# A change to a kernel

A Trainium2 kernel in Tile. Each change is traced through the code before it is run; then its result is given, and at the end why.

## The inputs

From the reference program:

~~~python
D_MODEL = 1024
BATCH = 1
SEQ = 512
DEPTH = 1
HEAD_DIM = 64
SWA_HEADS = 8
SWA_KV_HEADS = 2
SWA_GROUP = SWA_HEADS // SWA_KV_HEADS
WINDOW = 128
DIFF_HEADS = 4
DIFF_VDIM = 2 * HEAD_DIM
BLOCK = 128
D_FF = 2816
CONV_WIDTH = 3
RMS_EPS = 1e-6
NEG_INF = -1e30
SWA_Q = SWA_HEADS * HEAD_DIM
SWA_KV = SWA_KV_HEADS * HEAD_DIM
DIFF_QK = DIFF_HEADS * 2 * HEAD_DIM
DIFF_V = DIFF_HEADS * DIFF_VDIM
IN_COLS = SWA_Q + 2 * SWA_KV + 2 * DIFF_QK + DIFF_V + 2 * D_MODEL
kernel_name = "hybrid_swa_sink_diffattn_alibi_convffn_adaln"
_drawn_inputs = setup_inputs
def setup_inputs(seed: int = 0) -> dict:
    key = jax.random.key(seed)
    ks = jax.random.split(key, 20)
    nrm = lambda k, shape, s: jax.random.normal(k, shape, jnp.float32) * s
    D = D_MODEL
    return {
        "x": nrm(ks[0], (BATCH, SEQ, D), 1.0),
        "c": nrm(ks[1], (BATCH, D), 1.0),
        "w_ada": nrm(ks[2], (DEPTH, D, 6 * D), 0.5 * D ** -0.5),
        "b_ada": nrm(ks[3], (DEPTH, 6 * D), 0.02),
        "norm1_g": 1.0 + nrm(ks[4], (DEPTH, D), 0.02),
        "w_in": nrm(ks[5], (DEPTH, D, IN_COLS), D ** -0.5),
        "swa_sinks": nrm(ks[6], (DEPTH, SWA_HEADS), 1.0),
        "diff_lambda": nrm(ks[7], (DEPTH, 4, HEAD_DIM), 0.1),
        "diff_subln_g": 1.0 + nrm(ks[8], (DEPTH, DIFF_VDIM), 0.02),
        "w_branch_swa": nrm(ks[9], (DEPTH, SWA_Q, D), SWA_Q ** -0.5),
        "w_branch_diff": nrm(ks[10], (DEPTH, DIFF_V, D), DIFF_V ** -0.5),
        "w_out": nrm(ks[11], (DEPTH, D, D), D ** -0.5),
        "norm2_g": 1.0 + nrm(ks[12], (DEPTH, D), 0.02),
        "w_up": nrm(ks[13], (DEPTH, D, 2 * D_FF), D ** -0.5),
        "conv_w": nrm(ks[14], (DEPTH, CONV_WIDTH, D_FF), CONV_WIDTH ** -0.5),
        "conv_b": nrm(ks[15], (DEPTH, D_FF), 0.02),
        "w_down": nrm(ks[16], (DEPTH, D_FF, D), D_FF ** -0.5),
        "final_g": 1.0 + nrm(ks[17], (D,), 0.02),
    }
def setup_inputs(seed=0):
    import zlib
    import numpy as np
    out = dict(_drawn_inputs(seed))
    spreads = {}
    factors = {'norm1_g': 8.0,
     'swa_sinks': 100.505,
     'diff_lambda': 3.973,
     'diff_subln_g': 27.309,
     'norm2_g': 8.0,
     'conv_b': 22.233,
     'final_g': 24.826}
    for name, (base, spread) in spreads.items():
        noise = np.random.default_rng([zlib.crc32(name.encode()), seed]).standard_normal(out[name].shape)
        drawn = base * np.exp(spread * noise) if base else spread * noise
        out[name] = __import__('jax').numpy.asarray(drawn.astype(out[name].dtype))
    for name, factor in factors.items():
        out[name] = (out[name] * factor).astype(out[name].dtype)
    return out
~~~

## The kernel

This version passes the check below. Parts that the changes do not touch are left out, as marked.

~~~python
from contextlib import ExitStack
import concourse.bass as bass
import concourse.tile as tile
from concourse import mybir
from concourse.masks import make_identity
from concourse._compat import with_exitstack
F32 = mybir.dt.float32
F32R = mybir.dt.float32r
AF = mybir.ActivationFunctionType
ALU = mybir.AluOpType
PSUM = bass.MemoryType.PSUM
P = 128
D = 1024
S = 512
KT = D // P
NT = S // P
DFF = 2816
FT = DFF // P
EPS = 1e-6
NEG = -1e30
LAM_INIT = 0.2
SWA_PAIRS = 4
# ... lines 23 to 28 stand in the diff
COL_QD = 768
COL_KD = 1280
COL_VD = 1792
COL_GA = 2304
COL_GD = 3328
@with_exitstack
def kernel_body(
    ctx: ExitStack,
    tc: tile.TileContext,
    x: bass.AP,
    c: bass.AP,
    w_ada: bass.AP,
    b_ada: bass.AP,
    norm1_g: bass.AP,
    w_in: bass.AP,
    swa_sinks: bass.AP,
    diff_lambda: bass.AP,
    diff_subln_g: bass.AP,
    w_branch_swa: bass.AP,
    w_branch_diff: bass.AP,
    w_out: bass.AP,
    norm2_g: bass.AP,
    w_up: bass.AP,
    conv_w: bass.AP,
    conv_b: bass.AP,
    w_down: bass.AP,
    final_g: bass.AP,
    out: bass.AP,
):
    nc = tc.nc
    xd, wada, win, wout, wup, wdown = x[0], w_ada[0], w_in[0], w_out[0], w_up[0], w_down[0]
    wba, wbd, od = w_branch_swa[0], w_branch_diff[0], out[0]
    def pool(name, bufs=1, space=None, stack=ctx):
        kw = {} if space is None else {"space": space}
        return stack.enter_context(tc.tile_pool(name=name, bufs=bufs, reuse_waits="tile", **kw))
    cpool = pool("const")
    big = pool("big")
    wp = pool("w")
    ps = pool("ps", space=PSUM)
    def bank(tag, bufs, shape, name, dt=F32):
        return ps.tile(shape, dt, tag=tag, bufs=bufs, name=name)
    def fbank(name):
        return bank("f", 2, [P, S], name)
    def sbank(name, shape=(P, S)):
        return bank("s", 3, list(shape), name)
    def tbank(name, shape=(P, S)):
        return bank("t", 2, list(shape), name)
    def vbank(name):
        return bank("v", 1, [P, S], name)
    def raw_tile(shape, name):
        return wp.tile(shape, F32, tag="raw", bufs=4, name=name)
    def split_pair(raw, shape, name):
        hi = wp.tile(shape, F32R, tag="whi", bufs=WB, name=name + "_h")
        lo = wp.tile(shape, F32R, tag="wlo", bufs=WB, name=name + "_l")
        split(hi, lo, raw)
        return hi, lo
    def split(hi, lo, src):
        nc.scalar.copy(hi, src)
        nc.vector.tensor_sub(lo, src, hi.bitcast(F32))
    def mm3(o, lh, ll, rh, rl, start, stop):
        nc.tensor.matmul(o, lh, rh, start=start, stop=False)
        nc.tensor.matmul(o, lh, rl, start=False, stop=False)
        nc.tensor.matmul(o, ll, rh, start=False, stop=stop)
    def mm3_rows(groups):
        for a, b, start, stop in ((0, 0, True, False), (0, 1, False, False), (1, 0, False, True)):
            for o, lhs, rhs in groups:
                nc.tensor.matmul(o, lhs[a], rhs[b], start=start, stop=stop)
    ident = cpool.tile([P, P], F32, name="ident")
    make_identity(nc, ident)
    ones = cpool.tile([P, P], F32, name="ones")
    nc.gpsimd.memset(ones, 1.0)
    warm = cpool.tile([P, 1], F32, name="warm")
    nc.vector.memset(warm, 0.0)
    nc.scalar.activation(warm, warm, AF.Exp)
    onesr = cpool.tile([P, P], F32R, name="onesr")
    nc.vector.tensor_copy(onesr, ones)
# ... lines 105 to 110 left out
    dsw = cpool.tile([P, 256], F32, name="dsw")
    nc.gpsimd.iota(dsw, [[1, 256]], base=-128, channel_multiplier=-1, allow_small_or_imprecise_dtypes=True)
    nc.gpsimd.affine_select(dsw, dsw, [[-1, 256]], ALU.is_ge, NEG, base=128, channel_multiplier=1)
    nc.gpsimd.affine_select(dsw, dsw, [[1, 256]], ALU.is_gt, NEG, base=0, channel_multiplier=-1)
    ddf = cpool.tile([P, 512], F32, name="ddf")
    nc.gpsimd.iota(ddf, [[1, 512]], base=-384, channel_multiplier=-1, allow_small_or_imprecise_dtypes=True)
    nc.gpsimd.affine_select(ddf, ddf, [[-1, 512]], ALU.is_ge, NEG, base=384, channel_multiplier=1)
# ... lines 118 to 121 left out
    nc.scalar.dma_start(rows[0:16, :], b_ada[0, 0 : 2 * D].rearrange("(a p) -> a p", p=P))
# ... lines 123 to 125 left out
    sink = cpool.tile([P, 8], F32, name="sink")
    lamv = cpool.tile([P, 4, 64], F32, name="lamv")
    pc8 = tbank("pc8", (P, 8))
    nc.tensor.transpose(pc8, crow8, ident[:8, :8])
    def rstd_start(ssq, n, d, wpool, plus=None):
        ms = wpool.tile([P, n], F32, tag="rs_a", bufs=3, name="ms")
        if plus is None:
            nc.vector.tensor_scalar(ms, ssq, 1.0 / d, EPS, ALU.mult, ALU.add)
        else:
            nc.vector.scalar_tensor_tensor(ms, ssq, 1.0 / d, plus, ALU.mult, ALU.add)
# ... lines 136 to 138 left out
    def rstd_end(dst, ms, r0, n, wpool):
        t = wpool.tile([P, n], F32, tag="rs_b", bufs=3, name="rt")
        if n == 1:
            nc.vector.scalar_tensor_tensor(t, r0, r0, ms, ALU.mult, ALU.mult)
# ... lines 143 to 145 left out
        nc.vector.scalar_tensor_tensor(dst, t, -3.0, r0, ALU.add, ALU.mult)
    def rstd_m2(dst, ssq, n, d, wpool, plus=None):
        rstd_end(dst, *rstd_start(ssq, n, d, wpool, plus), n, wpool)
    hTh = big.tile([P, KT, S], F32R, tag="hTh", name="hTh")
    hTl = big.tile([P, KT, S], F32R, tag="hTl", name="hTl")
    p1 = ExitStack()
    pp = pool("p1", stack=p1)
    xn = pp.tile([P, NT, D], F32, name="xn")
    groups = ((0,), (1,), (2, 3), (4, 5), (6, 7))
    adaw, w0 = {}, {}
    def load_ada(g):
        k, m = g[0], len(g)
        aw = pp.tile([P, 2, KT, m * P], F32, tag="adaw", bufs=2, name=f"adaw{k}")
        for j, base in ((0, D), (1, 0)):
# ... lines 160 to 164 left out
    for t in range(NT):
        nc.sync.dma_start(xn[:, t], xd[t * P : (t + 1) * P, :])
    for g in groups:
        if g[0]:
            load_ada(g)
        for k in g:
            r = raw_tile([P, 768], f"w0_{k}")
            nc.sync.dma_start(r, win[k * P : (k + 1) * P, 0:768])
            w0[k] = r
    nc.sync.dma_start(sink, swa_sinks[0].partition_broadcast(P))
# ... lines 175 to 179 left out
    acc6 = [fbank("a0"), fbank("a1"), sbank("a2"), sbank("a3"), sbank("a4"), vbank("a5")]
    man = ExitStack()
    man.enter_context(tc.manual_schedule(engines={nc.vector.engine, nc.scalar.engine, nc.tensor.engine}))
    cs = cpool.tile([P, 8], F32, name="cs")
    nc.scalar.activation(cs, pc8, AF.Exp, scale=-1.0)
    nc.vector.tensor_scalar_add(cs, cs, 1.0)
# ... lines 186 to 195 left out
    ac, mods, wts = {}, {}, {}
    def ac_ops(gi, lo, hi):
        g = groups[gi]
        if lo == 0:
            ac[gi] = [pp.tile([P, 2, len(g) * P], F32, tag=f"ac{b}", bufs=2, name=f"ac{gi}_{b}") for b in range(2)]
# ... lines 201 to 209 left out
    def modulate(gi):
        for i, k in enumerate(groups[gi]):
            pa = tbank(f"pa{k}", (P, 2))
            for j in range(2):
                nc.tensor.matmul(
                    pa[:, j : j + 1], ac[gi][0][:, j, i * P : (i + 1) * P], ones[:, 0:1], start=True, stop=True
                )
            m = pp.tile([P, 2], F32, tag="mod", bufs=3, name=f"mod{k}")
            nc.vector.scalar_tensor_tensor(
                m[:, 0:1], pa[:, 0:1], bsc1[:, k : k + 1], n1g[:, k : k + 1], ALU.add, ALU.mult
# ... lines 220 to 222 left out
    def w0_views(k):
        wh, wl = wts[k]
        return [
            a.rearrange(f, **n)
            for a, f, n in (
                (w0[k][:, 0:512], "p (a i d) -> p i a d", dict(a=2, i=4)),
                (wh[:, 0:512], "p (i a d) -> p i a d", dict(i=4, a=2)),
                (wl[:, 0:512], "p (i a d) -> p i a d", dict(i=4, a=2)),
            )
        ]
    def split_hi(k):
        pl, nb = (wp, WB) if k % 2 == 0 else (pp, 2)
        wh = pl.tile([P, 768], F32R, tag="whi", bufs=nb, name=f"w0h{k}")
        wl = pl.tile([P, 768], F32R, tag="wlo", bufs=nb, name=f"w0l{k}")
        wts[k] = (wh, wl)
        rq, wq, lq = w0_views(k)
        nc.scalar.copy(wq, rq)
        nc.scalar.copy(wh[:, 512:768], w0[k][:, 512:768])
    def split_lo(k):
        wh, wl = wts[k]
        rq, wq, lq = w0_views(k)
        nc.vector.tensor_tensor(lq, rq, wq.bitcast(F32), ALU.subtract)
        nc.vector.tensor_sub(wl[:, 512:768], w0[k][:, 512:768], wh[:, 512:768].bitcast(F32))
    hfs = {}
    def h_tile(k):
        pt = tbank(f"xt{k}")
        for t in range(NT):
            nc.tensor.transpose(pt[:, t * P : (t + 1) * P], xn[:, t, k * P : (k + 1) * P], ident)
        hf = pp.tile([P, S], F32, tag="hf", bufs=2, name=f"hf{k}")
        nc.scalar.activation(hf, pt, AF.Identity, bias=mods[k][:, 1:2], scale=mods[k][:, 0:1])
        nc.scalar.copy(hTh[:, k], hf)
        hfs[k] = hf
    def h_low(k):
        nc.vector.tensor_sub(hTl[:, k], hfs[k], hTh[:, k].bitcast(F32))
    def mm_k(k, tiles=range(6)):
        wh, wl = wts[k]
        for i in tiles:
            sl = slice(i * P, (i + 1) * P)
            mm3(acc6[i], wh[:, sl], wl[:, sl], hTh[:, k], hTl[:, k], k == 0, k == KT - 1)
    def keep_warm(n):
        for i in range(n):
            nc.tensor.matmul(acc6[5][:, :P], ident, ones, start=True, stop=True)
    keep_warm(WARM)
    ac_ops(0, 0, KT)
    rst = pp.tile([P, NT], F32, name="rst")
    half = [None] * NT
    def stat(t):
        sq = pp.tile([P, D], F32, tag="sq", bufs=1, name=f"sq{t}")
        ss = pp.tile([P, 1], F32, tag="ss", bufs=4, name=f"ss{t}")
        nc.scalar.activation(sq, xn[:, t], AF.Square, accum_out=ss)
        half[t] = rstd_start(ss, 1, D, pp)
# ... lines 274 to 277 left out
    pt0 = tbank("xt0")
    def turn(t):
        nc.tensor.transpose(pt0[:, t * P : (t + 1) * P], xn[:, t, 0:P], ident)
    for t in range(NT):
        stat(t)
        if t:
            normalise(t - 1)
            turn(t - 1)
# ... lines 286 to 289 left out
    normalise(NT - 1)
    turn(NT - 1)
    hf0 = pp.tile([P, S], F32, tag="hf", bufs=2, name="hf0")
    nc.scalar.activation(hTh[:, 0], pt0, AF.Identity, bias=mods[0][:, 1:2], scale=mods[0][:, 0:1])
    nc.scalar.activation(hf0, pt0, AF.Identity, bias=mods[0][:, 1:2], scale=mods[0][:, 0:1])
    hfs[0] = hf0
    split_lo(0)
    for t in range(NT):
        nc.scalar.activation(xn[:, t, HEAD:], xn[:, t, HEAD:], AF.Copy, scale=rst[:, t : t + 1])
    h_low(0)
    for gi, g in enumerate(groups):
# ... lines 301 to 306 left out
        if nxt:
            ac_ops(gi + 1, 4, KT)
# ... lines 309 to 311 left out
        if gi == 0:
            wh, wl = wts[0]
            for lhs, rhs, start in ((wh, hTh, True), (wl, hTh, False), (wh, hTl, False)):
# ... lines 315 to 324 left out
    man.close()
    p1.close()
    at = ExitStack()
    ap = pool("att", stack=at)
    qa = big.tile([P, 4, 2, S], F32R, tag="qa", name="qa")
    kva = big.tile([P, 4096], F32R, tag="kva", name="kva")
    ka = kva[:, 0:1024].rearrange("p (a b) -> p a b", a=2)
    va = kva[:, 1024:3072].rearrange("p (a b d) -> p a b d", a=2, b=4)
    outa = big.tile([P, 2, 4, S], F32R, tag="outa", name="outa")
    def evac(hi, lo, src, scale=None):
        if scale is None:
            nc.scalar.copy(hi, src)
            nc.vector.tensor_sub(lo, src, hi.bitcast(F32))
        else:
            nc.scalar.activation(hi, src, AF.Copy, scale=scale)
            nc.vector.scalar_tensor_tensor(lo, src, scale, hi.bitcast(F32), ALU.mult, ALU.subtract)
    for i in range(4):
        evac(qa[:, i, 0], qa[:, i, 1], acc6[i], qsc[:, i : i + 1])
    evac(ka[:, 0], ka[:, 1], acc6[4])
    vT = ap.tile([P, S], F32, tag="tmp", bufs=2, name="vaT")
    nc.scalar.copy(vT, acc6[5])
    nc.gpsimd.memset(va.bitcast(F32), 0.0)
    pv = tbank("pva")
    for t in range(NT):
        nc.tensor.transpose(pv[:, t * P : (t + 1) * P], vT[:, t * P : (t + 1) * P], ident)
    pv3 = pv.rearrange("p (t d) -> p t d", t=NT)
    for a, cc in ((0, 0), (64, 192)):
        evac(va[:, 0, :, cc : cc + 64], va[:, 1, :, cc : cc + 64], pv3[:, :, a : a + 64])
    lp = cpool.tile([P, 2, 64], F32, name="lp")
    ls = cpool.tile([P, 2], F32, name="ls")
    nlam = cpool.tile([P, 1], F32, name="nlam")
    nc.vector.tensor_mul(lp, lamv[:, 0:4:2], lamv[:, 1:4:2])
    nc.vector.reduce_sum(ls, lp, axis=mybir.AxisListType.X)
    nc.scalar.activation(ls, ls, AF.Exp)
    nc.vector.tensor_sub(nlam, ls[:, 1:2], ls[:, 0:1])
    nc.vector.tensor_scalar_add(nlam, nlam, -LAM_INIT)
    nsink = cpool.tile([P, 8], F32, name="nsink")
    nc.vector.tensor_scalar_mul(nsink, sink, -1.0)
    def load_cols(src, col, name):
        r = raw_tile([P, KT, P], name)
        nc.sync.dma_start(r, src[:, col : col + P].rearrange("(a p) n -> p a n", p=P))
        return split_pair(r, [P, KT, P], name)
    def proj(o, wts, rh, rl, sl=slice(0, S)):
# ... lines 368 to 430 stand in the diff
                mm3(
                    o[:, kb * P : kb * P + w],
                    va[:, 0, kb, vs], va[:, 1, kb, vs],
                    ph[:, kb * 256 : kb * 256 + w], pl[:, kb * 256 : kb * 256 + w],
# ... lines 435 to 502 stand in the diff
            mm3(
                o[:, q0:], t[:, 4, k * P : (k + 1) * P], t[:, 5, k * P : (k + 1) * P],
                aTh[:, k * AW + q0 : k * AW + 512], aTl[:, k * AW + q0 : k * AW + 512],
                k == 0, k == NT - 1,
            )
        sq = ap.tile([P, S], F32, tag="tmp", bufs=2, name=f"sq{h}")
# ... lines 509 to 527 stand in the diff
        for k in range(0, KT, 2):
# ... lines 529 to 616 stand in the diff
    g1b = bp.tile([P, D], F32, name="g1b")
    brow(g1b, mod_rows[0])
    nc.vector.tensor_scalar_mul(g1b, g1b, 0.5)
    m2 = bp.tile([24, P], F32, name="m2")
    nc.gpsimd.dma_start(m2[0:16, :], mod_rows[1:3].rearrange("r (a p) -> (r a) p", p=P))
    nc.gpsimd.dma_start(m2[16:24, :], norm2_g[0].rearrange("(a p) -> a p", p=P))
    pm2 = tbank("pm2", (P, 24))
    nc.tensor.transpose(pm2, m2, ident[:24, :24])
    c2 = bp.tile([P, 24], F32, name="c2")
    nc.vector.tensor_copy(c2, pm2)
    s2c, a2c = c2[:, 0:8], c2[:, 8:16]
    nc.vector.scalar_tensor_tensor(a2c, a2c, 1.0, c2[:, 16:24], ALU.add, ALU.mult)
    nc.vector.tensor_scalar_mul(a2c, a2c, -0.5)
    x1 = big.tile([P, NT, D], F32, tag="qa", name="x1")
    for t in range(NT):
        nc.sync.dma_start(x1[:, t], xd[t * P : (t + 1) * P, :])
    def eight(name):
        return [
            [tbank(name + "0"), tbank(name + "1")],
            [fbank(name + "2"), fbank(name + "3")],
            [sbank(name + "4"), sbank(name + "5")],
            [sbank(name + "6"), vbank(name + "7")],
        ]
    def load_rows(src, k, name, gate):
        r = raw_tile([P, D], name)
        nc.sync.dma_start(r, src[k * P : (k + 1) * P, :])
        nc.vector.tensor_mul(r, r, gate)
        return split_pair(r, [P, D], name)
    def tok_proj(acc, lh, ll, wts, nk, done, half_done=None):
        def step(k, t, hfs=(0, 1)):
            wh, wl = wts[k]
            a = lh(k)[:, t * P : (t + 1) * P]
            b = ll(k)[:, t * P : (t + 1) * P]
            for hf in hfs:
                sl = slice(hf * S, (hf + 1) * S)
                nc.tensor.matmul(acc[t][hf], a, wh[:, sl], start=k == 0, stop=False)
                nc.tensor.matmul(acc[t][hf], a, wl[:, sl], start=False, stop=False)
            for hf in hfs:
                sl = slice(hf * S, (hf + 1) * S)
                nc.tensor.matmul(acc[t][hf], b, wh[:, sl], start=False, stop=k == nk - 1)
        for k in range(nk - TAIL):
            for t in range(NT):
                step(k, t)
        for t in range(NT):
            for hfs in ((0,), (1,)) if t == NT - 1 else ((0, 1),):
                for k in range(nk - TAIL, nk):
# ... lines 663 to 666 left out
    h2h = big.tile([P, KT, S], F32R, tag="hTh", name="h2h")
    h2l = big.tile([P, KT, S], F32R, tag="hTl", name="h2l")
    oacc = eight("oc")
    wo = [load_rows(wout, k, f"wo{k}", g1b) for k in range(KT)]
    def add_and_stat(acc, dst, x, wpool, name):
        ss = []
        for hf in range(2):
            sl = slice(hf * S, (hf + 1) * S)
            nc.vector.tensor_add(dst[:, sl], x[:, sl], acc[hf])
            sq = wpool.tile([P, S], F32, tag="sq2", bufs=1, name=f"sq{name}{hf}")
            s1 = wpool.tile([P, 1], F32, tag="ss2", bufs=6, name=f"ss{name}{hf}")
            nc.scalar.activation(sq, dst[:, sl], AF.Square, accum_out=s1)
            if hf == 0:
                nc.vector.tensor_scalar(s1, s1, 1.0 / D, EPS, ALU.mult, ALU.add)
            ss.append(s1)
        rs = wpool.tile([P, 1], F32, tag="rs2", bufs=4, name=f"rs{name}")
        rstd_m2(rs, ss[1], 1, D, wpool, plus=ss[0])
        return rs
    xns = []
    def after_out(t):
        rs = add_and_stat(oacc[t], x1[:, t], x1[:, t], bp, f"o{t}")
        xt = bp.tile([P, D], F32, tag="xt", bufs=4, name=f"xnb{t}")
        nc.vector.tensor_scalar_mul(xt, x1[:, t], rs)
        xns.append(xt)
        if t % 2 == 0:
            return
        ts2 = slice((t - 1) * P, (t + 1) * P)
        for g in range(4):
            tp = tbank(f"th{t}_{g}", (P, 2, 256))
            for kk in range(2):
                for u in range(2):
                    nc.tensor.transpose(
                        tp[:, kk, u * P : (u + 1) * P], xns[t - 1 + u][:, (2 * g + kk) * P : (2 * g + kk + 1) * P], ident
                    )
            hf = bp.tile([P, 2, 256], F32, tag="h2f", bufs=2, name=f"h2f{t}_{g}")
            for kk in range(2):
                k = 2 * g + kk
                nc.scalar.activation(hf[:, kk], tp[:, kk], AF.Identity, bias=s2c[:, k : k + 1], scale=a2c[:, k : k + 1])
            split(h2h[:, 2 * g : 2 * g + 2, ts2], h2l[:, 2 * g : 2 * g + 2, ts2], hf)
    tok_proj(oacc, lambda k: mgh[:, k], lambda k: mgl[:, k], wo, KT, after_out)
    br.close()
    ff = ExitStack()
    fp = pool("ff", stack=ff)
    gT = fp.tile([P, FT, S], F32, name="gT")
    g2b = fp.tile([P, D], F32, name="g2b")
    fgb = fp.tile([P, D], F32, name="fgb")
    brow(g2b, mod_rows[3])
    brow(fgb, final_g)
    nc.vector.tensor_scalar_mul(fgb, fgb, -0.5)
    pcv = tbank("pcv", (P, 88))
    nc.tensor.transpose(pcv, crow, ident[:88, :88])
# ... lines 718 to 720 left out
    def glu(j, pA, pG):
        cc = fp.tile([P, S], F32, tag="cc", bufs=2, name=f"cc{j}")
        nc.scalar.activation(cc, pA, AF.Identity, bias=cv[:, 66 + j : 67 + j], scale=cv[:, 44 + j : 45 + j])
        nc.vector.scalar_tensor_tensor(cc[:, 1:], pA[:, : S - 1], cv[:, 22 + j : 23 + j], cc[:, 1:], ALU.mult, ALU.add)
        nc.vector.scalar_tensor_tensor(cc[:, 2:], pA[:, : S - 2], cv[:, j : j + 1], cc[:, 2:], ALU.mult, ALU.add)
        nc.scalar.activation(cc, cc, AF.Gelu)
        nc.vector.tensor_mul(gT[:, j], cc, pG)
    for j in range(FT):
        fb = fbank if j % 2 == 0 else sbank
        pA, pG = fb(f"ua{j}"), fb(f"ug{j}")
        if j < 2:
            early = big.tile([P, 2, 2, KT, P], F32R, tag=("kva", "outa")[j], name=f"early{j}")
            pair = []
            for m in range(2):
                r = raw_tile([P, KT, P], f"wu{j}{m}")
                c0 = m * DFF + j * P
                nc.sync.dma_start(r, wup[:, c0 : c0 + P].rearrange("(a p) n -> p a n", p=P))
                split(early[:, m, 0], early[:, m, 1], r)
                pair.append((early[:, m, 0], early[:, m, 1]))
            wa, wg = pair
        else:
            wa = load_cols(wup, j * P, f"wua{j}")
            wg = load_cols(wup, DFF + j * P, f"wug{j}")
        ups.append((pA, pG, wa, wg))
        if j == 0:
            continue
        if j == 1:
            for sl in (slice(0, 256), slice(256, 512)):
                for qA, qG, ua, ug in ups:
                    proj(qA, ua, h2h, h2l, sl)
                    proj(qG, ug, h2h, h2l, sl)
            glu(0, *ups[0][:2])
            glu(1, *ups[1][:2])
        else:
            proj(pA, wa, h2h, h2l)
            proj(pG, wg, h2h, h2l)
            glu(j, pA, pG)
    dacc = eight("dc")
    gs, wd = [], []
    for k in range(FT):
        wd.append(load_rows(wdown, k, f"wd{k}", g2b))
        gh = fp.tile([P, S], F32R, tag="gh", bufs=3, name=f"gh{k}")
        gl = fp.tile([P, S], F32R, tag="gl", bufs=3, name=f"gl{k}")
        split(gh, gl, gT[:, k])
        gs.append((gh, gl))
    ys, parts = {}, {}
    def add_half(t, hf):
        if hf == 0:
            ys[t] = fp.tile([P, D], F32, tag="y", bufs=2, name=f"y{t}")
        sl = slice(hf * S, (hf + 1) * S)
        nc.vector.tensor_add(ys[t][:, sl], x1[:, t, sl], dacc[t][hf])
        sq = fp.tile([P, S], F32, tag="sq2", bufs=1, name=f"sqd{t}{hf}")
# ... lines 773 to 782 left out
    def finish(t):
        rs = fp.tile([P, 1], F32, tag="rs2", bufs=4, name=f"rsd{t}")
        rstd_end(rs, *parts[t], 1, fp)
        for hf in range(2):
# ... lines 787 to 818 left out
def kernel(**inputs):
# ... lines 820 to 824 left out
    for name in _INS:
        a = _np.ascontiguousarray(inputs[name])
        arrays[f"in_{name}_dram"] = a
        args.append(nc.dram_tensor(f"in_{name}_dram", a.shape, mybir.dt.from_np(a.dtype), kind="ExternalInput").ap())
    for i, (shape, dtype) in enumerate(_OUTS):
        dt = mybir.dt.from_np(_np.dtype(dtype))
        args.append(nc.dram_tensor(f"out_{i}_dram", shape, dt, kind="ExternalOutput").ap())
# ... lines 832 to 835 left out
~~~

## The check

Each version is built for the chip and then run in the instruction-level simulator with its race detector on. The run must end, and the outputs must be finite and agree with the reference within bounds. A version can fail by a data race, a semaphore race, a deadlock, NaN or inf, wrong values, a read of memory that it has not written, or a refusal by the build. The simulator fills memory that was never written with NaN and refuses most reads of bytes that still belong to an earlier tile. Tile gives a tile its slot at its first write; tiles of one tag take their slots in the order in which the code first writes them, while other ready work may be reordered; a deadlock over slots is found when the kernel is built.

## Change 1, to the kernel above

~~~diff
--- before.py
+++ after.py
@@ -23,6 +23,8 @@
 DIFF_HEADS = 4
 WB = 3
 HP = 100000
+ST = 5
+ADA_LAG = 12
 WARM = 14
 COL_KA = 512
 COL_VA = 640
@@ -368,63 +370,105 @@
         wh, wl = wts
         for k in range(KT):
             mm3(o[:, sl], wh[:, k], wl[:, k], rh[:, k, sl], rl[:, k, sl], k == 0, k == KT - 1)
-    def swa_pair(i):
-        sls = [2.0 ** -(i + 1), 2.0 ** -(i + 5)]
-        mx = ap.tile([P, 2, NT], F32, tag="mx", bufs=2, name=f"mx{i}")
-        nm = ap.tile([P, 2, NT], F32, tag="nm", bufs=2, name=f"nm{i}")
-        lsum = ap.tile([P, 2, NT], F32, tag="lsum", bufs=2, name=f"lsum{i}")
-        es = ap.tile([P, 2, NT], F32, tag="es", bufs=2, name=f"es{i}")
-        sb = [ap.tile([P, 2, 256], F32, tag="st", bufs=6, name=f"st{i}_{n}") for n in range(NT)]
-        for n0 in (0, 2):
-            sps = [sbank(f"sw{i}_{n0}_{j}", (P, 2, 256)) for j in range(2)]
-            for n in (n0, n0 + 1):
-                w = P if n == 0 else 2 * P
-                k0 = max(0, n - 1) * P
-                qs, ks = slice(n * P, (n + 1) * P), slice(k0, k0 + w)
-                mm3_rows([
-                    (
-                        sps[j][:, n - n0, :w],
-                        [qa[64 * j : 64 * j + 64, i, b, qs] for b in range(2)],
-                        [ka[64 * j : 64 * j + 64, b, ks] for b in range(2)],
-                    )
-                    for j in range(2)
-                ])
-                for j in range(2):
-                    nc.vector.tensor_tensor_reduce(
-                        sb[n][:, j, :w], sps[j][:, n - n0, :w], dsw[:, 256 - w : 256], 1.0, -3e38, ALU.add, ALU.max,
-                        mx[:, j, n : n + 1],
-                    )
+    man = ExitStack()
+    man.enter_context(tc.manual_schedule(engines={nc.tensor.engine}))
+    units, loaded, later = [], [], []
+    current = []
+    def prefetch():
+        while units and len(loaded) < 2:
+            load, run = units.pop(0)
+            loaded.append((load(), run))
+    def fill(n):
+        for _ in range(n):
+            if not current:
+                prefetch()
+                if not loaded:
+                    return
+                wts, run = loaded.pop(0)
+                current.append(run(wts))
+                prefetch()
+            try:
+                next(current[0])
+            except StopIteration:
+                current.clear()
+            for e in list(later):
+                e[0] -= 1
+                if e[0] <= 0:
+                    later.remove(e)
+                    e[1]()
+    def after(n, fn):
+        later.append([n, fn])
+    def steps(o, wts, rhs, nk, k0=0, cl=slice(0, P)):
+        wh, wl = wts
+        for k in range(nk):
+            mm3(o, wh[:, k, cl], wl[:, k, cl], rhs[0][k0 + k], rhs[1][k0 + k], k == 0, k == nk - 1)
+            if k % 2 == 1 and k < nk - 1:
+                yield
+    hT = ([hTh[:, k] for k in range(KT)], [hTl[:, k] for k in range(KT)])
+    class Pair:
+        pass
+    def swa_scores(i, n0):
+        if n0 == 0:
+            c = pairs[i] = Pair()
+            c.mx, c.nm, c.lsum, c.es = (
+                ap.tile([P, 2, NT], F32, tag=t, bufs=2, name=f"{t}{i}") for t in ("mx", "nm", "lsum", "es")
+            )
+            c.sb = [ap.tile([P, 2, 256], F32, tag="st", bufs=ST, name=f"st{i}_{n}") for n in range(NT)]
+            c.pT = []
+        c = pairs[i]
+        sps = [sbank(f"sw{i}_{n0}_{j}", (P, 2, 256)) for j in range(2)]
+        for n in (n0, n0 + 1):
+            w = P if n == 0 else 2 * P
+            k0 = max(0, n - 1) * P
+            qs, ks = slice(n * P, (n + 1) * P), slice(k0, k0 + w)
+            mm3_rows([
+                (
+                    sps[j][:, n - n0, :w],
+                    [qa[64 * j : 64 * j + 64, i, b, qs] for b in range(2)],
+                    [ka[64 * j : 64 * j + 64, b, ks] for b in range(2)],
+                )
+                for j in range(2)
+            ])
+            for j in range(2):
+                nc.vector.tensor_tensor_reduce(
+                    c.sb[n][:, j, :w], sps[j][:, n - n0, :w], dsw[:, 256 - w : 256], 1.0, -3e38, ALU.add, ALU.max,
+                    c.mx[:, j, n : n + 1],
+                )
+        if n0 == 0:
+            return
         for j in range(2):
             h = i + 4 * j
-            nc.vector.tensor_scalar(nm[:, j], mx[:, j], -sls[j], nsink[:, h : h + 1], ALU.mult, ALU.min)
-            nc.scalar.activation(es[:, j], nm[:, j], AF.Exp, bias=sink[:, h : h + 1])
+            slope = 2.0 ** -(h + 1)
+            nc.vector.tensor_scalar(c.nm[:, j], c.mx[:, j], -slope, nsink[:, h : h + 1], ALU.mult, ALU.min)
+            nc.scalar.activation(c.es[:, j], c.nm[:, j], AF.Exp, bias=sink[:, h : h + 1])
             for n in range(NT):
                 w = P if n == 0 else 2 * P
                 nc.scalar.activation(
-                    sb[n][:, j, :w], sb[n][:, j, :w], AF.Exp, bias=nm[:, j, n : n + 1], scale=sls[j],
-                    accum_out=lsum[:, j, n : n + 1],
+                    c.sb[n][:, j, :w], c.sb[n][:, j, :w], AF.Exp, bias=c.nm[:, j, n : n + 1], scale=slope,
+                    accum_out=c.lsum[:, j, n : n + 1],
                 )
-        nc.vector.tensor_add(lsum, lsum, es)
-        nc.vector.reciprocal(lsum, lsum)
-        pT = []
-        for j in range(2):
-            ph = ap.tile([P, 1024], F32R, tag="aTh", bufs=2, name=f"pTh{i}_{j}")
-            pl = ap.tile([P, 1024], F32R, tag="aTl", bufs=2, name=f"pTl{i}_{j}")
+            nc.vector.tensor_add(c.lsum[:, j], c.lsum[:, j], c.es[:, j])
+            nc.vector.reciprocal(c.lsum[:, j], c.lsum[:, j])
             for n in range(NT):
                 w = P if n == 0 else 2 * P
-                nc.vector.tensor_scalar_mul(sb[n][:, j, :w], sb[n][:, j, :w], lsum[:, j, n : n + 1])
-            for b in range(2):
-                wb = 512 if b == 0 else 384
-                tp = tbank(f"tp{i}_{j}_{b}")
-                for m in range(wb // P):
-                    kb, n = 2 * b + m // 2, 2 * b + m // 2 + m % 2
-                    off = (kb - max(0, n - 1)) * P
-                    nc.tensor.transpose(tp[:, m * P : (m + 1) * P], sb[n][:, j, off : off + P], ident)
-                evac(ph[:, b * 512 : b * 512 + wb], pl[:, b * 512 : b * 512 + wb], tp[:, :wb])
-            pT.append((ph, pl))
+                nc.vector.tensor_scalar_mul(c.sb[n][:, j, :w], c.sb[n][:, j, :w], c.lsum[:, j, n : n + 1])
+    def swa_transpose(i, j):
+        c = pairs[i]
+        ph = ap.tile([P, 1024], F32R, tag="aTh", bufs=2, name=f"pTh{i}_{j}")
+        pl = ap.tile([P, 1024], F32R, tag="aTl", bufs=2, name=f"pTl{i}_{j}")
+        for b in range(2):
+            wb = 512 if b == 0 else 384
+            tp = tbank(f"tp{i}_{j}_{b}")
+            for m in range(wb // P):
+                kb, n = 2 * b + m // 2, 2 * b + m // 2 + m % 2
+                off = (kb - max(0, n - 1)) * P
+                nc.tensor.transpose(tp[:, m * P : (m + 1) * P], c.sb[n][:, j, off : off + P], ident)
+            evac(ph[:, b * 512 : b * 512 + wb], pl[:, b * 512 : b * 512 + wb], tp[:, :wb])
+        c.pT.append((ph, pl))
+    def swa_values(i):
         o = vbank(f"oa{i}")
         for j in range(2):
-            ph, pl = pT[j]
+            ph, pl = pairs[i].pT[j]
             vs = slice(P * j, P * j + P)
             for kb in (0, 2, 1, 3):
                 w = P if kb == 3 else 2 * P
@@ -435,68 +479,78 @@
                     j == 0 and kb == 0, j == 1 and kb == 3,
                 )
         evac(outa[:, 0, i], outa[:, 1, i], o)
-    def diff_proj(h):
-        t = ap.tile([P, 6, S], F32R, tag="qkv", bufs=2, name=f"qkv{h}")
-        pq = fbank(f"pq{h}")
-        proj(pq, load_cols(win, COL_QD + h * P, f"wq{h}"), hTh, hTl)
-        evac(t[:, 0], t[:, 1], pq, 2.0 ** (2 * h - 1))
-        pk = fbank(f"pk{h}")
-        proj(pk, load_cols(win, COL_KD + h * P, f"wk{h}"), hTh, hTl)
-        evac(t[:, 2], t[:, 3], pk)
-        pw = fbank(f"pw{h}")
-        proj(pw, load_cols(win, COL_VD + h * P, f"wv{h}"), hTh, hTl)
-        vT = ap.tile([P, S], F32, tag="tmp", bufs=2, name=f"vT{h}")
-        nc.scalar.copy(vT, pw)
-        pv = tbank(f"pv{h}")
-        for k in range(NT):
-            nc.tensor.transpose(pv[:, k * P : (k + 1) * P], vT[:, k * P : (k + 1) * P], ident)
-        evac(t[:, 4], t[:, 5], pv)
-        return t
+    heads = {}
+    def add_head(h):
+        def q(wts):
+            t = heads[h] = ap.tile([P, 6, S], F32R, tag="qkv", bufs=2, name=f"qkv{h}")
+            o = fbank(f"pq{h}")
+            yield from steps(o, wts, hT, KT)
+            evac(t[:, 0], t[:, 1], o, 2.0 ** (2 * h - 1))
+        def k(wts):
+            t = heads[h]
+            o = fbank(f"pk{h}")
+            yield from steps(o, wts, hT, KT)
+            evac(t[:, 2], t[:, 3], o)
+        def v(wts):
+            t = heads[h]
+            o = fbank(f"pw{h}")
+            yield from steps(o, wts, hT, KT)
+            vT = ap.tile([P, S], F32, tag="tmp", bufs=2, name=f"vT{h}")
+            nc.scalar.copy(vT, o)
+            def turn():
+                pv = tbank(f"pv{h}")
+                for m in range(NT):
+                    nc.tensor.transpose(pv[:, m * P : (m + 1) * P], vT[:, m * P : (m + 1) * P], ident)
+                evac(t[:, 4], t[:, 5], pv)
+            after(2, turn)
+        for run, col in ((q, COL_QD), (k, COL_KD), (v, COL_VD)):
+            units.append((lambda col=col: load_cols(win, col + h * P, f"w{col}_{h}"), run))
     AW = 384
-    def diff_head(h, t, outd):
+    def diff_scores(s):
+        h, n = divmod(s, NT)
+        t = heads[h]
         slope = 2.0 ** (-2 * (h + 1))
-        aTh = ap.tile([P, 1664], F32R, tag="aTh", bufs=2, name=f"aTh{h}")
-        aTl = ap.tile([P, 1664], F32R, tag="aTl", bufs=2, name=f"aTl{h}")
-        for n in range(NT):
-            w = (n + 1) * P
-            dl = ddf[:, 512 - w : 512]
-            if n == 0:
-                first = [sbank(f"sd{h}_{m}", (P, 2, 256)) for m in range(2)]
-            sps = [first[m][:, n, :w] if n < 2 else sbank(f"sd{h}_{n}_{m}")[:, :w] for m in range(2)]
-            mx = ap.tile([P, 2], F32, tag="dmx", bufs=3, name=f"dmx{h}_{n}")
-            lsum = ap.tile([P, 2], F32, tag="dls", bufs=3, name=f"dls{h}_{n}")
-            pm = []
-            mm3_rows([
-                (
-                    sps[m],
-                    [t[64 * m : 64 * m + 64, b, n * P : (n + 1) * P] for b in range(2)],
-                    [t[64 * m : 64 * m + 64, 2 + b, :w] for b in range(2)],
-                )
-                for m in range(2)
-            ])
-            for m in range(2):
-                st = ap.tile([P, w], F32, tag="st", bufs=6, name=f"sd{h}_{n}_{m}")
-                nc.vector.tensor_tensor_reduce(
-                    st, sps[m], dl, 1.0, -3e38, ALU.add, ALU.max, mx[:, m : m + 1]
-                )
-                pm.append(st)
-            nc.vector.tensor_scalar_mul(mx, mx, -slope)
-            for m in range(2):
-                nc.scalar.activation(
-                    pm[m], pm[m], AF.Exp, bias=mx[:, m : m + 1], scale=slope, accum_out=lsum[:, m : m + 1]
-                )
-            nc.vector.reciprocal(lsum, lsum)
-            nc.vector.tensor_mul(lsum[:, 1:2], lsum[:, 1:2], nlam)
-            nc.vector.tensor_scalar_mul(pm[1], pm[1], lsum[:, 1:2])
-            nc.vector.scalar_tensor_tensor(pm[0], pm[0], lsum[:, 0:1], pm[1], ALU.mult, ALU.add)
-            tp = tbank(f"td{h}_{n}")
-            for k in range(n + 1):
-                nc.tensor.transpose(tp[:, k * P : (k + 1) * P], pm[0][:, k * P : (k + 1) * P], ident)
-            blk = slice(n, 4 * n + 1, 3)
-            evac(
-                aTh.rearrange("p (b q) -> p b q", q=P)[:, blk], aTl.rearrange("p (b q) -> p b q", q=P)[:, blk],
-                tp[:, : (n + 1) * P].rearrange("p (k q) -> p k q", q=P),
+        w = (n + 1) * P
+        dl = ddf[:, 512 - w : 512]
+        if n == 0:
+            firsts[h] = [sbank(f"sd{h}_{m}", (P, 2, 256)) for m in range(2)]
+        sps = [firsts[h][m][:, n, :w] if n < 2 else sbank(f"sd{h}_{n}_{m}")[:, :w] for m in range(2)]
+        mx = ap.tile([P, 2], F32, tag="dmx", bufs=3, name=f"dmx{h}_{n}")
+        lsum = ap.tile([P, 2], F32, tag="dls", bufs=3, name=f"dls{h}_{n}")
+        pm = []
+        mm3_rows([
+            (
+                sps[m],
+                [t[64 * m : 64 * m + 64, b, n * P : (n + 1) * P] for b in range(2)],
+                [t[64 * m : 64 * m + 64, 2 + b, :w] for b in range(2)],
             )
+            for m in range(2)
+        ])
+        for m in range(2):
+            st = ap.tile([P, w], F32, tag="st", bufs=ST, name=f"sd{h}_{n}_{m}")
+            nc.vector.tensor_tensor_reduce(st, sps[m], dl, 1.0, -3e38, ALU.add, ALU.max, mx[:, m : m + 1])
+            pm.append(st)
+        nc.vector.tensor_scalar_mul(mx, mx, -slope)
+        for m in range(2):
+            nc.scalar.activation(
+                pm[m], pm[m], AF.Exp, bias=mx[:, m : m + 1], scale=slope, accum_out=lsum[:, m : m + 1]
+            )
+        nc.vector.reciprocal(lsum, lsum)
+        nc.vector.tensor_mul(lsum[:, 1:2], lsum[:, 1:2], nlam)
+        nc.vector.tensor_scalar_mul(pm[1], pm[1], lsum[:, 1:2])
+        nc.vector.scalar_tensor_tensor(pm[0], pm[0], lsum[:, 0:1], pm[1], ALU.mult, ALU.add)
+        probs[s] = pm[0]
+    def diff_transpose(s):
+        h, n = divmod(s, NT)
+        if n == 0:
+            aTs[h] = [ap.tile([P, 1664], F32R, tag=g, bufs=2, name=f"{g}{h}") for g in ("aTh", "aTl")]
+        tp = tbank(f"td{h}_{n}")
+        for k in range(n + 1):
+            nc.tensor.transpose(tp[:, k * P : (k + 1) * P], probs[s][:, k * P : (k + 1) * P], ident)
+        hi, lo = (a.rearrange("p (b q) -> p b q", q=P)[:, n : 4 * n + 1 : 3] for a in aTs[h])
+        evac(hi, lo, tp[:, : (n + 1) * P].rearrange("p (k q) -> p k q", q=P))
+    def diff_values(h):
+        t, (aTh, aTl) = heads[h], aTs[h]
         o = vbank(f"od{h}")
         for k in range(NT):
             q0 = k * P
@@ -509,19 +563,23 @@
         of = ap.tile([P, S], F32, tag="of", bufs=2, name=f"of{h}")
         nc.scalar.activation(sq, o, AF.Square)
         nc.scalar.activation(of, o, AF.Copy, scale=sublnc)
-        pss = tbank(f"pss{h}", (P, NT))
-        for n in range(NT):
-            nc.tensor.matmul(pss[:, n : n + 1], sq[:, n * P : (n + 1) * P], ones[:, 0:1], start=True, stop=True)
-        rs = ap.tile([P, NT], F32, tag="drs", bufs=2, name=f"drs{h}")
-        rstd_m2(rs, pss, NT, P, ap)
-        rb = tbank(f"rb{h}")
-        for n in range(NT):
-            nc.tensor.transpose(rb[:, n * P : (n + 1) * P], rs[:, n : n + 1].to_broadcast([P, P]), ident)
-        nc.vector.tensor_mul(of, of, rb)
-        split(outd[:, 0, h], outd[:, 1, h], of)
+        def stats():
+            pss = tbank(f"pss{h}", (P, NT))
+            for n in range(NT):
+                nc.tensor.matmul(pss[:, n : n + 1], sq[:, n * P : (n + 1) * P], ones[:, 0:1], start=True, stop=True)
+            rs = ap.tile([P, NT], F32, tag="drs", bufs=2, name=f"drs{h}")
+            rstd_m2(rs, pss, NT, P, ap)
+            def spread():
+                rb = tbank(f"rb{h}")
+                for n in range(NT):
+                    nc.tensor.transpose(rb[:, n * P : (n + 1) * P], rs[:, n : n + 1].to_broadcast([P, P]), ident)
+                nc.vector.tensor_mul(of, of, rb)
+                split(outd[:, 0, h], outd[:, 1, h], of)
+            after(3, spread)
+        after(2, stats)
     mod_rows = tc.dram_tile([4, D], F32, name="mod_rows")
-    def ada_row(idx, j, hf):
-        c0 = j * D + hf * S
+    def ada_row(idx, hf):
+        c0 = (2 + idx) * D + hf * S
         ac = ap.tile([P, S], F32, tag="arow", bufs=1, name=f"arow{idx}{hf}")
         nc.gpsimd.memset(ac, 0.0)
         nc.gpsimd.dma_start(ac[0:1, :], b_ada[0:1, c0 : c0 + S])
@@ -529,88 +587,137 @@
             r = raw_tile([P, 2, S], f"ra{idx}{hf}_{k}")
             nc.sync.dma_start(r, wada[k * P : (k + 2) * P, c0 : c0 + S].rearrange("(a p) n -> p a n", p=P))
             with tc.high_priority(offset=HP):
-              for a in range(2):
-                nc.vector.scalar_tensor_tensor(ac, r[:, a], cs[:, k + a : k + a + 1], ac, ALU.mult, ALU.add)
+                for a in range(2):
+                    nc.vector.scalar_tensor_tensor(ac, r[:, a], cs[:, k + a : k + a + 1], ac, ALU.mult, ALU.add)
         ah = ap.tile([P, S], F32R, tag="arh", bufs=1, name=f"arh{idx}{hf}")
         al = ap.tile([P, S], F32R, tag="arl", bufs=1, name=f"arl{idx}{hf}")
         split(ah, al, ac)
-        pr = tbank(f"pr{idx}{hf}")
-        nc.tensor.matmul(pr, onesr, ah, start=True, stop=False)
-        nc.tensor.matmul(pr, onesr, al, start=False, stop=True)
-        row = ap.tile([1, S], F32, tag="mrow", bufs=1, name=f"mrow{idx}{hf}")
-        nc.scalar.copy(row, pr[0:1, :])
-        nc.gpsimd.dma_start(mod_rows[idx : idx + 1, hf * S : (hf + 1) * S], row)
+        def spread():
+            pr = tbank(f"pr{idx}{hf}")
+            nc.tensor.matmul(pr, onesr, ah, start=True, stop=False)
+            nc.tensor.matmul(pr, onesr, al, start=False, stop=True)
+            row = ap.tile([1, S], F32, tag="mrow", bufs=1, name=f"mrow{idx}{hf}")
+            nc.scalar.copy(row, pr[0:1, :])
+            nc.gpsimd.dma_start(mod_rows[idx : idx + 1, hf * S : (hf + 1) * S], row)
+        after(ADA_LAG, spread)
+    pair_w = {}
+    def add_gate_a(j):
+        def gate(wts):
+            o = fbank(f"pga{j}")
+            yield from steps(o, wts, hT, KT)
+            nc.scalar.activation(ta[:, j], o, AF.Tanh, scale=0.5)
+        def load():
+            if j % 2 == 0:
+                r = raw_tile([P, 4, 2 * P], f"wba{j}")
+                for a in range(2):
+                    nc.sync.dma_start(
+                        r[64 * a : 64 * a + 64],
+                        wba[256 * a : 256 * a + 256, j * P : (j + 2) * P].rearrange("(i p) n -> p i n", p=64),
+                    )
+                pair_w["a"] = split_pair(r, [P, 4, 2 * P], f"wba{j}")
+            return pair_w["a"]
+        def branch(wts):
+            o = fbank(f"pA{j}")
+            rhs = [[outa[:, b, k] for k in range(4)] for b in range(2)]
+            yield from steps(o, wts, rhs, 4, cl=slice(j % 2 * P, j % 2 * P + P))
+            nc.vector.scalar_tensor_tensor(ta[:, j], ta[:, j], 1.0, o, ALU.add, ALU.mult)
+        units.append((lambda: load_cols(win, COL_GA + j * P, f"wga{j}"), gate))
+        units.append((load, branch))
+    pairs, firsts, probs, aTs = {}, {}, {}, {}
+    ada = [(idx, hf) for idx in range(4) for hf in range(2)]
+    add_head(0)
+    add_head(1)
+    fill(2)
+    swa_scores(0, 0)
+    fill(1)
+    swa_scores(0, 2)
+    fill(1)
     for i in range(SWA_PAIRS):
-        swa_pair(i)
-    heads = []
-    for h in range(2):
-        heads.append(diff_proj(h))
-        ada_row(0, 2, h)
+        if i + 1 < SWA_PAIRS:
+            swa_scores(i + 1, 0)
+            fill(1)
+            swa_scores(i + 1, 2)
+        fill(1)
+        if ada and i > 0:
+            ada_row(*ada.pop(0))
+        swa_transpose(i, 0)
+        fill(1)
+        swa_transpose(i, 1)
+        fill(2)
+        swa_values(i)
+    while units or loaded or current:
+        fill(1)
     outd = big.tile([P, 2, 4, S], F32R, tag="kva", name="outd")
     ta = big.tile([P, KT, S], F32, tag="qa", name="ta")
-    ada_left = [(1, 3, 0), (1, 3, 1), (2, 4, 0), (2, 4, 1), (3, 5, 0), (3, 5, 1)]
-    wa_pair = []
-    def gate_a(j):
-        pg = fbank(f"pga{j}")
-        proj(pg, load_cols(win, COL_GA + j * P, f"wga{j}"), hTh, hTl)
-        nc.scalar.activation(ta[:, j], pg, AF.Tanh, scale=0.5)
-        if j % 2 == 0:
-            r = raw_tile([P, 4, 2 * P], f"wba{j}")
-            for a in range(2):
-                nc.sync.dma_start(
-                    r[64 * a : 64 * a + 64],
-                    wba[256 * a : 256 * a + 256, j * P : (j + 2) * P].rearrange("(i p) n -> p i n", p=64),
-                )
-            wa_pair[:] = split_pair(r, [P, 4, 2 * P], f"wba{j}")
-        wh, wl = wa_pair
-        pA = fbank(f"pA{j}")
-        cl = slice(j % 2 * P, j % 2 * P + P)
-        for k in range(4):
-            mm3(pA, wh[:, k, cl], wl[:, k, cl], outa[:, 0, k], outa[:, 1, k], k == 0, k == 3)
-        nc.vector.scalar_tensor_tensor(ta[:, j], ta[:, j], 1.0, pA, ALU.add, ALU.mult)
-    for h in range(DIFF_HEADS):
-        diff_head(h, heads[h], outd)
-        gate_a(2 * h)
-        ada_row(*ada_left[h])
-        gate_a(2 * h + 1)
-        if h + 2 < DIFF_HEADS:
-            heads.append(diff_proj(h + 2))
-        if h + 4 < 6:
-            ada_row(*ada_left[h + 4])
+    for j in range(2):
+        add_gate_a(j)
+    diff_scores(0)
+    for s in range(4 * DIFF_HEADS):
+        h, n = divmod(s, NT)
+        if n == 0 and 0 < h < 3:
+            add_head(h + 1)
+        elif s == 12:
+            add_gate_a(2)
+            add_gate_a(3)
+        if n == 1 and ada:
+            ada_row(*ada.pop(0))
+        if s + 1 < 4 * DIFF_HEADS:
+            diff_scores(s + 1)
+        fill(1)
+        diff_transpose(s)
+        fill(1)
+        if n == 0 and h:
+            diff_values(h - 1)
+        fill(1)
+    for j in range(4, KT):
+        add_gate_a(j)
+    fill(1)
+    diff_values(DIFF_HEADS - 1)
+    while ada:
+        fill(6)
+        ada_row(*ada.pop(0))
+    while units or loaded or current or later:
+        fill(1)
     at.close()
     br = ExitStack()
     bp = pool("br", stack=br)
     mgh = bp.tile([P, KT, S], F32R, name="mgh")
     mgl = bp.tile([P, KT, S], F32R, name="mgl")
-    tds, wd_pair = [], []
-    def gate_d(j):
-        pg = fbank(f"pgd{j}")
-        proj(pg, load_cols(win, COL_GD + j * P, f"wgd{j}"), hTh, hTl)
-        td = bp.tile([P, S], F32, tag="td", bufs=3, name=f"td{j}")
-        nc.scalar.activation(td, pg, AF.Tanh, scale=0.5)
-        tds.append(td)
-    def merge(j):
-        if j % 2 == 0:
-            r = raw_tile([P, 4, 2 * P], f"wbd{j}")
-            nc.sync.dma_start(r, wbd[:, j * P : (j + 2) * P].rearrange("(i p) n -> p i n", p=P))
-            wh = bp.tile([P, 4, 2 * P], F32R, tag="wbh", bufs=1, name=f"wbdh{j}")
-            wl = bp.tile([P, 4, 2 * P], F32R, tag="wbl", bufs=1, name=f"wbdl{j}")
-            split(wh, wl, r)
-            wd_pair[:] = wh, wl
-        wh, wl = wd_pair
-        pB = sbank(f"pB{j}")
-        cl = slice(j % 2 * P, j % 2 * P + P)
-        for k in range(4):
-            mm3(pB, wh[:, k, cl], wl[:, k, cl], outd[:, 0, k], outd[:, 1, k], k == 0, k == 3)
-        td = tds[j]
-        nc.vector.scalar_tensor_tensor(td, td, 1.0, pB, ALU.add, ALU.mult)
-        nc.vector.tensor_add(td, td, ta[:, j])
-        split(mgh[:, j], mgl[:, j], td)
+    tds = {}
+    def add_gate_d(j):
+        def gate(wts):
+            o = fbank(f"pgd{j}")
+            yield from steps(o, wts, hT, KT)
+            tds[j] = bp.tile([P, S], F32, tag="td", bufs=3, name=f"td{j}")
+            nc.scalar.activation(tds[j], o, AF.Tanh, scale=0.5)
+        units.append((lambda: load_cols(win, COL_GD + j * P, f"wgd{j}"), gate))
+    def add_merge(j):
+        def load():
+            if j % 2 == 0:
+                r = raw_tile([P, 4, 2 * P], f"wbd{j}")
+                nc.sync.dma_start(r, wbd[:, j * P : (j + 2) * P].rearrange("(i p) n -> p i n", p=P))
+                wh = bp.tile([P, 4, 2 * P], F32R, tag="wbh", bufs=1, name=f"wbdh{j}")
+                wl = bp.tile([P, 4, 2 * P], F32R, tag="wbl", bufs=1, name=f"wbdl{j}")
+                split(wh, wl, r)
+                pair_w["d"] = wh, wl
+            return pair_w["d"]
+        def branch(wts):
+            o = sbank(f"pB{j}")
+            rhs = [[outd[:, b, k] for k in range(4)] for b in range(2)]
+            yield from steps(o, wts, rhs, 4, cl=slice(j % 2 * P, j % 2 * P + P))
+            td = tds[j]
+            nc.vector.scalar_tensor_tensor(td, td, 1.0, o, ALU.add, ALU.mult)
+            nc.vector.tensor_add(td, td, ta[:, j])
+            split(mgh[:, j], mgl[:, j], td)
+        units.append((load, branch))
     for j in range(KT):
-        gate_d(j)
+        add_gate_d(j)
         if j:
-            merge(j - 1)
-    merge(KT - 1)
+            add_merge(j - 1)
+    add_merge(KT - 1)
+    while units or loaded or current:
+        fill(1)
+    man.close()
     def brow(dst, src):
         nc.gpsimd.dma_start(dst, src.partition_broadcast(P))
     TAIL = 3
~~~

### Trace

1. The hunks, in order.
 - Constants: `ST = 5` and `ADA_LAG = 12` are added.
 - Attention: `swa_pair` becomes `swa_scores`, `swa_transpose` and `swa_values`. TensorE is put under `manual_schedule`. `units`/`loaded`/`later`/`fill` interleave projection steps. Tag `st` goes from 6 slots to `ST` = 5. PSUM tags `s` (3), `t` (2), `f` (2) and `v` (1) keep their counts.
 - Diff attention: `diff_proj`/`diff_head` become `add_head`, `diff_scores`, `diff_transpose` and `diff_values`, using tags `qkv`, `aTh`/`aTl`, `tmp`, `of`.
 - Sub-layer norm: the statistics move into `stats` and `spread`, deferred with `after`.
 - `ada_row`: its two matmuls are deferred by 12 steps. Tags `arow`, `arh`, `arl`, `mrow` have 1 slot each.
 - Driver: new SWA and diff loops, gate/branch/merge units, and `man.close()` before `brow`.

2. Does the Python tracing end? `while units or loaded or current or later: fill(1)` would spin if only `later` were left, because `fill` does `if not loaded: return` before it counts `later` down. A unit of `nk` = 8 yields at k = 1, 3, 5 and takes 4 calls; a unit of `nk` = 4 takes 2. A gate with its branch is 6 steps.
 - The diff loop has 16 trips of 3 fills. Gates 0 and 1 use 12 (s = 0..3), head 2 uses 12 (s = 4..7), head 3 uses 12 (s = 8..11), gates 2 and 3 use 12 (s = 12..15).
 - Gates 4 to 7 then add 24. `fill(1)` leaves 23. `ada` had 8 rows: 3 go in the SWA loop (i = 1, 2, 3) and 4 at n == 1, so 1 is left.
 - `fill(6)` leaves 17, and the last row needs 12. `stats` and its `spread` also fall due within the 23. The loop ends.

3. Are heads ready before their scores? `diff_scores(8)` is called in trip s = 7, after 9 fills of head 2, so q (4) and k (4) are complete. The `turn` of v runs on the next fill in s = 8, while `diff_values(2)` comes in s = 12. Head 3 follows the same pattern. The read order closes.

4. Can `arh`/`arl` with one slot block, since `spread` is deferred by 12? SWA row i = 1 is traced after 11 fills, so its `spread` lands at step 23. Row i = 2 is traced at step 16 and its split must wait for step 23. The weights that steps 16 to 23 use are k1 and v1, loaded when q1 starts at step 13, before row i = 2's raw tiles. PE therefore reaches step 23 without needing that split. Row i = 3 (step 20) waits on `arow`, freed by row 2's split after step 23. `gate_a` 0 loads behind it and is needed at step 25. No cycle is visible here.

5. Now tag `st` in the SWA loop. `c.sb = [ap.tile([P, 2, 256], F32, tag="st", bufs=ST, ...) for n in range(NT)]` declares four tiles per pair, each taking its slot at its first write, the `tensor_tensor_reduce`.
 - `swa_scores(0, 0)` writes st0_0 and st0_1; `swa_scores(0, 2)` writes st0_2 and st0_3. Four of 5 slots are held.
 - Their last readers are the transposes in `swa_transpose(0, 0)` and `swa_transpose(0, 1)`: `nc.tensor.transpose(tp[...], c.sb[n][:, j, off : off + P], ident)`. st0_0 is read for both j values, so it is released only after `swa_transpose(0, 1)` has read it.

6. Trip i = 0 of the driver. The code order is `swa_scores(1, 0)`, `fill(1)`, `swa_scores(1, 2)`, `fill(1)`, `swa_transpose(0, 0)`. In `swa_scores(1, 0)`:
 - n = 0: the reduces write st1_0, which takes the fifth slot.
 - n = 1: the reduces write st1_1. No slot is left; it waits for a pair 0 tile, so for pair 0's transposes.
 Does that only delay VectorE? A delay would be harmless if PE could go on to the transposes. What PE must pass first is `swa_scores(1, 2)`.

7. PSUM tag `s`, 3 slots. `sps = [sbank(f"sw{i}_{n0}_{j}", ...) for j in range(2)]` gives two banks per call.
 - sw1_0_0 and sw1_0_1 each hold n = 0 in `[:, 0]` and n = 1 in `[:, 1]`. Each is read by the n = 1 reduce for its j, the one writing st1_1. Neither bank can be released before st1_1 has a slot.
 - The third `s` slot can go to sw1_2_0 once pair 0's reduces are done, which need only the four slots already held.
 - sw1_2_1 then needs a fourth bank, so it waits for sw1_0_0 or sw1_0_1. In `mm3_rows` the second matmul of the first row of `groups` is the first write to sw1_2_1.

8. Can PE skip past that matmul? `man.enter_context(tc.manual_schedule(engines={nc.tensor.engine}))` fixes PE to the written order. The Trainium skill's page "TensorE: Matmul & The Clock Gate" also states that only LDWEIGHTS is pulled ahead and MATMULs stay in program order; a transpose is a MATMUL there. So `swa_transpose(0, ...)` stands behind the blocked matmul.
 The cycle is: sw1_2_1's first matmul waits for sw1_0_0's release; that waits for the n = 1 reduce; that waits for an `st` slot; that waits for pair 0's transposes; those wait behind sw1_2_1's matmul on PE.

9. Does a count agree with the earlier value? With 6 slots, st1_0 and st1_1 would both fit beside pair 0, both `s` banks would drain, and PE would reach the transposes with st1_2 and st1_3 waiting harmlessly. Six is the minimum for this order and the code has 5. Could another tile free a slot? `st` is otherwise used only by `diff_scores`, traced later, so none does. `fill(1)` uses other tags, `f`, `t`, `tmp` and `qkv` among them, and frees no `st` slot.

10. Remaining places, briefly. In `diff_scores`, two `st` tiles per step, with one step ahead, make 4 at once, which fits 5. `outd` on tag `kva` and `ta` on `qa` are first written after the last SWA reads in PE order. New operands keep their engines: PSUM is read by ScalarE and VectorE only, and DMAs touch SBUF and DRAM.

11. Weighing. Steps 2 to 4 and 10 close. Steps 5 to 9 give a cycle that holds on every schedule, because PE order is fixed and slots are counted at first writes in code order. It is met while Tile allocates slots for the second SWA pair, at build time and before any value is computed. The forecast is a deadlock over slots of `st` and `s`.

Verdict before the run: it deadlocks (chance of passing: 4 in 100).

### Result

The version deadlocked.

~~~text
DeadlockException: Deadlock detected!
Tile arow10_1332 (needed by I-1333, InstMemset from kernel.py::584) is waiting for a slot of tag 'arow' of pool 'att' (bufs=1); all of that tag's slots are held by arow01_1225.
Tile st1_1_782 (needed by I-801, InstCustomDveAnt from kernel.py::433) is waiting for a slot of tag 'st' of pool 'att' (bufs=5); all of that tag's slots are held by st0_0_699, st0_1_700, st0_2_701, st0_3_702, st1_0_781.
Tile sw1_2_1_817 (needed by I-819, InstMatmult from kernel.py::97) is waiting for a slot of tag 's' of pool 'ps' (bufs=3); all of that tag's slots are held by sw1_0_0_785, sw1_0_1_786, sw1_2_0_816.
Tile w1280_1_h_910 (needed by I-912, InstTensorCopy from kernel.py::88) is waiting for a slot of tag 'whi' of pool 'w' (bufs=3); all of that tag's slots are held by w1280_0_h_671, w1792_0_h_677, w768_1_h_805.
Tile arh01_1244 (needed by I-1246, InstTensorCopy from kernel.py::88) is waiting for a slot of tag 'arh' of pool 'att' (bufs=1); all of that tag's slots are held by arh00_1047.
Tile ra10_4_1343 (needed by I-1344, InstDMACopy from kernel.py::588) is waiting for a slot of tag 'raw' of pool 'w' (bufs=4); all of that tag's slots are held by ra10_0_1335, ra10_2_1339, w1280_1_908, w1792_1_1089.
If the tiles on a line above must be live at the same time, raise bufs= for their tag or give some of them another tag.
  line 939, in kernel: with tile.TileContext(nc) as tc:
~~~

## Trying a fix

Steps 5 to 9 found this fault: the message's st1_1_782, refused by `bufs=5`, holds up sw1_2_1_817, whose tag `s` has sw1_0_0_785 and sw1_0_1_786. The `arow`, `arh`, `whi` and `raw` lines wait behind PE. The repair tried first supplies the sixth `st` slot.

~~~diff
--- before.py
+++ after.py
@@ -24,5 +24,5 @@
 WB = 3
 HP = 100000
-ST = 5
+ST = 6
 ADA_LAG = 12
 WARM = 14
~~~

Four tiles of pair 0 plus st1_0 and st1_1 fill six slots, so both first `s` banks drain and PE reaches the transposes. The kernel before the change already had six `st` slots beside the same tags, so space should hold. The deferred rows remain the risk: row 01 needs the spread at step 23, whose weights load earlier, and row 10 needs the one at step 28. A hidden race or later deadlock weighs less. Chance of passing: 82 in 100.

The patched version deadlocked.

~~~text
DeadlockException: Deadlock detected!
Tile arow10_1332 (needed by I-1333, InstMemset from kernel.py::584) is waiting for a slot of tag 'arow' of pool 'att' (bufs=1); all of that tag's slots are held by arow01_1225.
Tile w1280_1_h_910 (needed by I-912, InstTensorCopy from kernel.py::88) is waiting for a slot of tag 'whi' of pool 'w' (bufs=3); all of that tag's slots are held by w1280_0_h_671, w1792_0_h_677, w768_1_h_805.
Tile st1_2_783 (needed by I-824, InstCustomDveAnt from kernel.py::433) is waiting for a slot of tag 'st' of pool 'att' (bufs=6); all of that tag's slots are held by st0_0_699, st0_1_700, st0_2_701, st0_3_702, st1_0_781, st1_1_782.
Tile arh01_1244 (needed by I-1246, InstTensorCopy from kernel.py::88) is waiting for a slot of tag 'arh' of pool 'att' (bufs=1); all of that tag's slots are held by arh00_1047.
[cut]
~~~

### A second try, on top of the first

The sixth slot removed the st1_1_782 line, but the patch fell short: six is not the minimum for this order. Now I-824, the n = 2 reduce, needs st1_2_783 while st0_0_699 to st0_3_702, st1_0_781 and st1_1_782 hold all six. The rest is cut. In `swa_scores(1, 2)`, `sps[j][:, n - n0, :w]` puts n = 2 and n = 3 in one PSUM bank. Tile orders TensorE behind another engine's earlier access to that bank, so the n = 3 matmuls wait for I-824. `swa_transpose(0, ...)`, which frees `st0_*`, stands behind them on PE. The `arow`, `arh` and `whi` lines are also behind PE. The order needs seven slots; placing `swa_scores(i + 1, 2)` after both transposes makes six enough without more space.

~~~diff
--- before.py
+++ after.py
@@ -637,5 +637,4 @@
             swa_scores(i + 1, 0)
             fill(1)
-            swa_scores(i + 1, 2)
         fill(1)
         if ada and i > 0:
@@ -644,4 +643,6 @@
         fill(1)
         swa_transpose(i, 1)
+        if i + 1 < SWA_PAIRS:
+            swa_scores(i + 1, 2)
         fill(2)
         swa_values(i)
~~~

Before the transposes only st0_0 to st0_3, st1_0 and st1_1 need slots, six in all; st1_2 and st1_3 follow PE work already passed. Later pairs repeat this count. The fill count is unchanged, so the deferred rows keep their steps, and no tag grows. In `diff_scores` four tiles fit. What remains is a hidden fault in the deferred rows or the later gates, since neither run got beyond this point. Chance of passing: 80 in 100.

The patched version passed the check.

The run confirms that the fault is gone in the simulator, with `ADA_LAG = 12` kept; the patched version was not run on a chip. The patch cures the fault and gives up one overlap: `swa_scores(i + 1, 2)` no longer runs ahead of pair i's transposes. Whether the new order needs the sixth slot, and whether seven slots would do in the order of change 1, was not run. "PE reaches the transposes" in the first try's forecast is false: it still stopped before them.

## Why change 1 failed

The deciding rules: a slot is held until its tile's last use (for `st`, the transposes' read), and TensorE under `manual_schedule` may not pass a blocked matmul. They come from the code and the messages. Before the change, `swa_pair` wrote one pair's four `st` tiles and then its own transposes, so its six slots did not have to hold most of a second pair, and TensorE was not kept in written order there.

The first try uncovered a second ring. Tile orders accesses by two engines to one PSUM bank of a tile, disjoint columns included. The matmuls of the second block in a bank therefore follow the reduces of the first, and those reduces need a slot of `st`. A third tile of the next pair must have its slot before the queue reaches the transposes; by count the written order needs seven. The message does not print this bank wait; it is inferred from the code and Tile's rule, and the passing run agrees with it.

On a chip. The build stops while the instructions are being ordered, so no program exists and nothing reaches a chip.

The trace in hindsight. Steps 5 to 8 decided it, and the first message bears out the ring. Step 8 took the fixed TensorE order from the name `manual_schedule`; the message agrees.

Step 9 is false in "Six is the minimum for this order" and in "PE would reach the transposes with st1_2 and st1_3 waiting harmlessly". With six slots the version still deadlocked: st1_2 has to be written before the n = 3 matmuls can enter its bank. By count seven would do (not run).

Step 4 is false in "The weights that steps 16 to 23 use are k1 and v1, loaded when q1 starts at step 13": step 16 is the last of q1, and k1 is loaded when v0 starts at step 9; only v1 is loaded at step 13. Both still come before the row traced after 16 fills. The patched version keeps a lag of 12 and passed, so the `arow` and `arh` waits did not form a ring of their own in that order.

To carry over. When a change issues the next pair's scores ahead of the previous pair's transposes on an engine kept in written order, count the slots both pairs hold at once, and count the PSUM banks that cannot drain, or cannot take their second block, until those slots exist.
